# A change to a kernel

A Trainium2 kernel in raw Bass. Each change is traced through the code before it is run; then its result is given, and at the end why.

## The inputs

From the reference program:

~~~python
D_MODEL = 1024
BATCH = 1
SEQ = 256
DEPTH = 1
N_META = 16
S5_WIDTH = D_MODEL // 2
S5_GROUP = 16
S5_GROUPS = S5_WIDTH // S5_GROUP
S5_STATE = 64
DT_MIN = 1e-3
DT_MAX = 1e-1
M_HEADS = 4
M_DK = D_MODEL // 8
M_DV = D_MODEL // 4
M_QK_WIDTH = M_HEADS * M_DK
M_V_WIDTH = M_HEADS * M_DV
M_CHUNK = 64
CONV_WIDTH = 4
D_FF = 4 * D_MODEL
ALPHA = (2.0 * DEPTH) ** 0.25
BETA = (8.0 * DEPTH) ** -0.25
LN_EPS = 1e-5
IN_SIZES = (S5_WIDTH, M_QK_WIDTH, M_QK_WIDTH, M_V_WIDTH, M_V_WIDTH, M_HEADS, M_HEADS, D_MODEL, D_MODEL)
IN_WIDTH = sum(IN_SIZES)
F_GATE_OFFSET = S5_WIDTH + 2 * M_QK_WIDTH + 2 * M_V_WIDTH + M_HEADS
MIX_WIDTH = D_MODEL
MOBA_HEAD_DIM = 64
MOBA_WIDTH = MIX_WIDTH // 2
MOBA_HEADS = MOBA_WIDTH // MOBA_HEAD_DIM
MOBA_BLOCK = 256
MOBA_TOPK = 3
MOBA_Q_CHUNK = 64
GDN_HEAD_DIM = 128
GDN_WIDTH = MIX_WIDTH - MOBA_WIDTH
GDN_HEADS = GDN_WIDTH // GDN_HEAD_DIM
GDN_CONV = 4
GDN_CHUNK = 64
N_GROUPS = 4
EXPERTS_PER_GROUP = 8
EXPERT_TOPK = 2
RMS_EPS = 1e-6
def setup_inputs(seed=0):
    out = dict(first_inputs(seed))
    for name, value in second_inputs(seed + 1).items():
        if name != "x":
            out[name + "_2"] = value
    return out
def setup_inputs(seed=0):
    import zlib
    import numpy as np
    out = dict(_drawn_inputs(seed))
    spreads = {}
    factors = {'qk_conv_b': 4.526,
     's5_lambda_re': 8.0,
     's5_lambda_im': 5.262,
     's5_b_re': 3.906,
     's5_b_im': 4.082,
     's5_c_re': 3.799,
     's5_c_im': 3.537,
     'm_norm_g': 2.924,
     'final_norm_2': 2.859}
    for name, (base, spread) in spreads.items():
        noise = np.random.default_rng([zlib.crc32(name.encode()), seed]).standard_normal(out[name].shape)
        drawn = base * np.exp(spread * noise) if base else spread * noise
        out[name] = __import__('jax').numpy.asarray(drawn.astype(out[name].dtype))
    for name, factor in factors.items():
        out[name] = (out[name] * factor).astype(out[name].dtype)
    return out
~~~

## The kernel

This version passes the check below. Parts that the changes do not touch are left out, as marked.

~~~python
from contextlib import ExitStack
import math
import concourse.bass as bass
from concourse import mybir
FP32 = mybir.dt.float32
FP32R = mybir.dt.float32r
I32 = mybir.dt.int32
ALU = mybir.AluOpType
ACT = mybir.ActivationFunctionType
AX = mybir.AxisListType
P = 128
D = 1024
KT = D // P
SEQ = 256
META = 16
LEN = META + SEQ
TT = SEQ // P
CHUNK = 16
NCH = LEN // CHUNK
S5W, GRP, STATE = 512, 16, 64
NST = (S5W // GRP) * STATE // P
UT = S5W // P
HEADS, DK, DV = 4, 128, 256
# ... lines 24 to 27 left out
NE, EG, NG, EF = 32, 8, 4, 256
SLOTS = 4
# ... lines 30 to 39 left out
def stream_plan():
    plan = [("u", 0, 1)]
    plan += [("qk", i, 1) for i in range(2)]
    plan += [("v", i, 1) for i in range(2)]
    plan += [("o", i, 1) for i in range(2)]
    plan += [("g", i, 1) for i in range(3)]
    plan += [("glu", i, 2) for i in range(2)]
    plan += [("g", 3, 1)]
    plan += [("mout", i, 1) for i in range(2)]
    plan += [("wo", i, 1) for i in range(2)]
# ... lines 50 to 56 stand in the diff
    return plan
STREAM = stream_plan()
CHUNK_AT = {(n, i): at for at, (n, i, _) in enumerate(STREAM)}
def loaded_count(at):
    return 16 * sum(d for k, (_, _, d) in enumerate(STREAM[:at + 1]) if k % SLOTS == at % SLOTS)
def bank_plan():
    order = [("prow", 0), ("prow", 1)] + [("xT", t) for t in range(KT)] + [("lam", 0)]
    order += [("u", t) for t in range(UT)] + [("bT", 0), ("bT", 1), ("cT", 0), ("cT", 1)]
    order += [("bu", k) for k in range(2 * NST)]
    order += [("qk", t) for t in range(8)] + [("i", 0), ("f", 0)]
    order += [("v", k) for k in range(6)] + [("o", k) for k in range(4)]
    order += [("g", t) for t in range(8)]
    order += [("y", t) for t in range(UT)] + [("g", t) for t in range(8, 12)] + [("z", t) for t in range(KT)] + [("gm", 0)]
    for h in range(HEADS):
        order += [("ms", h), ("s", h)]
    order += [("h", k) for k in range(2 * HEADS)] + [("g", t) for t in range(12, 16)]
    order += [("oT", t) for t in range(KT)]
    order += [("ym", t) for t in range(KT)] + [("wo", k) for k in range(4)] + [("h1T", t) for t in range(KT)]
    first = plan_from(order, {})
    uses = {}
    for bank, _ in first.values():
        uses[bank] = uses.get(bank, 0) + 1
# ... lines 79 to 89 stand in the diff
    order += [("wout", k) for k in range(4)] + [("x3T", t) for t in range(KT)] + [("rt", 0), ("rt", 1), ("cum", 0), ("comb", 0)] + [("sT", b) for b in range(4)]
    second = plan_from(order, uses)
    return {**first, **second}
def plan_from(order, uses):
    uses, plan = dict(uses), {}
    for k, name in enumerate(order):
        bank = k % 8
        plan[name] = (bank, uses.get(bank, 0))
        uses[bank] = uses.get(bank, 0) + 1
    return plan
BANK = bank_plan()
def build(nc, a):
    ctx = ExitStack()
    with ctx:
# ... lines 104 to 109 left out
        S = Sems()
        ring = sb("weight_ring", [P, SLOTS, 4096])
        tokA = sb("tokA", [P, TT, D])
        tokB = sb("tokB", [P, TT, D])
        with nc.sbuf_tensor("split", [P, 15360], FP32R) as split:
            pass
        hT = sb("hT", [P, KT, LEN])
# ... lines 117 to 121 left out
        XR = sb("state_region", [P, 2 * NST * LEN])
# ... lines 123 to 126 left out
        ident = sb("ident", [P, P])
# ... lines 128 to 153 left out
        X = XR[:].rearrange("p (c i s n) -> p c i s n", c=2, i=NST, s=CHUNK)
# ... lines 155 to 176 left out
        bcL = XR[:, 4608:4608 + 2 * D].rearrange("p (c n) -> p c n", c=2)
# ... lines 178 to 190 left out
        def bank(*name):
            return ps[BANK[name][0]]
        def slot(name, i, cols):
            return ring[:, CHUNK_AT[name, i] % SLOTS, :].rearrange("p (k n) -> p k n", n=cols)
# ... lines 195 to 200 left out
        gz = vR[:, 1024:2048].rearrange("p (t n) -> p t n", t=TT)
# ... lines 202 to 205 left out
        Tm = convR[:, 0:1024].rearrange("p (q n) -> p q n", q=8)
        Tt = convR[:, 1024:2048].rearrange("p (q n) -> p q n", q=8)
# ... lines 208 to 236 left out
        mv = col(6)
# ... lines 238 to 247 left out
        comb = col(2 * NE)
# ... lines 249 to 254 left out
        def full(*name):
            return S[f"bank{BANK[name][0]}_full"], 1
        def filled(*name):
            return S[f"bank{BANK[name][0]}_full"], BANK[name][1] + 1
        def read(*name):
            return S[f"bank{BANK[name][0]}_read"], 1
        def drained(*name):
            return S[f"bank{BANK[name][0]}_read"], BANK[name][1] + 1
        @block.sync
        def _(sp):
            def w_rows(w, k0, nk, c0, nc_):
                return w[k0 * P:(k0 + nk) * P, c0:c0 + nc_].rearrange("(k p) n -> p k n", p=P)
            w_in, w2 = a["w_in"][0], a["w_in_2"][0]
            def dram(name, i):
# ... lines 269 to 289 left out
                if name == "gz":
                    return [w_rows(w2, 0, KT, C2_GZ, 512)]
                if name == "mv":
# ... lines 293 to 295 left out
            def chunk_used(at):
# ... lines 297 to 302 left out
                    return filled({"glu": "z", "mout": "ym"}.get(name, name), 4 * i + 3)
                if name == "v":
# ... lines 305 to 311 stand in the diff
                    sp.wait_ge(*chunk_used(at - SLOTS))
                srcs = dram(name, i)
                size = 4096 // len(srcs)
                for k, src in enumerate(srcs):
                    dst = ring[:, at % SLOTS, k * size:(k + 1) * size].rearrange("p (k n) -> p k n", n=512)
                    sp.dma_start(dst, src).then_inc(S[f"slot{at % SLOTS}_loaded"], 16)
# ... lines 318 to 345 left out
            def load_ffn(j, q):
                s = (base + q) % SLOTS
                sp.dma_start(ring[:, s, 0:2048].rearrange("p (k n) -> p k n", n=256),
                             wup[bass.ds(j, 1)].squeeze(0)).then_inc(S[f"slot{s}_loaded"], 16)
                sp.dma_start(ring[:, s, 2048:4096].rearrange("p (k n) -> p k n", n=D),
                             wdn[bass.ds(j, 1)].squeeze(0)).then_inc(S[f"slot{s}_loaded"], 16)
# ... lines 352 to 364 left out
            def load_gate_up(e, q):
                s = (base + 2 * q) % SLOTS
                for c, w in enumerate((wg, wu)):
                    sp.dma_start(ring[:, s, 2048 * c:2048 * c + 2048].rearrange("p (k n) -> p k n", n=EF),
                                 w[bass.ds(e, 1)].squeeze(0)).then_inc(S[f"slot{s}_loaded"], 16)
            def load_down(e, q):
                s = (base + 2 * q + 1) % SLOTS
                sp.dma_start(ring[:, s, 0:2048].rearrange("p (k n) -> p k n", n=D),
                             wd[bass.ds(e, 1)].squeeze(0)).then_inc(S[f"slot{s}_loaded"], 16)
# ... lines 374 to 393 left out
            for t in range(TT):
                sp.wait_ge(S["out_ready"], t + 1)
                sp.dma_start(a["out"][0, t * P:(t + 1) * P, :], tokB[:, t, :]).then_inc(S["out_written"], 16)
            sp.wait_ge(S["out_written"], 16 * TT)
        @block.tensor
        def _(pe):
            def free(*name):
                b, n = BANK[name]
                if n:
                    pe.wait_ge(S[f"bank{b}_read"], n)
                return ps[b]
            def arrived(name, i):
                at = CHUNK_AT[name, i]
                pe.wait_ge(S[f"slot{at % SLOTS}_loaded"], loaded_count(at))
# ... lines 408 to 411 left out
            def project_tok(o, w, xT, nk, n0, n1):
                for k in range(nk):
                    last = nc.tensor.matmul(o, xT[:, k, n0:n1], w[:, k, :], start=(k == 0), stop=(k == nk - 1))
                return last
            pe.wait_ge(S["const_ready"], 1)
            pe.wait_ge(S["prow_loaded"], PROW_DMAS * 16)
            for c, n in ((0, P), (1, NROW1)):
                o = free("prow", c)
                nc.tensor.transpose(o[:, 0:n], prow[0:n, c, :], ident[0:n, 0:n]).then_inc(*full("prow", c))
# ... lines 421 to 435 left out
            for t in range(UT):
                o = free("u", t)
                project_T(o[:, 0:LEN], slot("u", 0, 512), t * P, hT, KT, 0, LEN).then_inc(*full("u", t))
# ... lines 439 to 460 left out
            for t in range(8):
# ... lines 462 to 464 left out
                project_T(o[:, 0:LEN], slot("qk", t // 4, 512), (t % 4) * P, hT, KT, 0, LEN).then_inc(*full("qk", t))
# ... lines 466 to 473 left out
            for k in range(6):
# ... lines 475 to 478 left out
                project_tok(o[0:n1 - n0, :], slot("v", k // 3, 512), hT, KT, n0, n1).then_inc(*full("v", k))
            for k in range(4):
# ... lines 481 to 484 left out
                project_tok(o[:, :], slot("o", k // 2, 512), hT, KT, n0, n1).then_inc(*full("o", k))
# ... lines 486 to 580 left out
            pe.sem_inc(S["ffn_down"], 1)
# ... lines 582 to 615 left out
            for c, name in enumerate(("ga", "gb")):
                o = free(name, 0)
                for k in range(KT):
                    last = nc.tensor.matmul(o[0:GH, 0:SEQ], wif2[:, k, 4 * c:4 * c + 4], hT[:, k, 0:SEQ],
                                            start=(k == 0), stop=(k == KT - 1))
                last.then_inc(*full(name, 0))
            for t in range(12):
                if t % 4 == 0:
                    arrived("gqkv", t // 4)
                o = free("gqkv", t)
                project_T(o[:, 0:SEQ], slot("gqkv", t // 4, 512), (t % 4) * P, hT, KT, 0, SEQ)\
# ... lines 627 to 629 left out
            for m in range(TT):
                nc.tensor.transpose(o[:, 4 * m:4 * m + 4], rows[:, 3, m * P:(m + 1) * P], ident[0:GH, 0:GH])
                last = nc.tensor.transpose(o[:, 8 + 4 * m:12 + 4 * m], rows[:, 4, m * P:(m + 1) * P], ident[0:GH, 0:GH])
            last.then_inc(*full("Gc", 0))
            for t in range(8):
                if t % 4 == 0:
                    arrived("mqk", t // 4)
                o = free("mqk", t)
                project_T(o[:, 0:SEQ], slot("mqk", t // 4, 512), (t % 4) * P, hT, KT, 0, SEQ)\
                    .then_inc(*full("mqk", t))
            for t in range(4):
                pe.wait_ge(S["gsq_ready"], t + 1)
# ... lines 642 to 652 stand in the diff
                for h in range(GH):
                    last = nc.tensor.transpose(o[:, h * P:(h + 1) * P], gconv[:, 8 + h, m * P:(m + 1) * P], ident[:])
                last.then_inc(*full("vk", m))
# ... lines 656 to 667 left out
            def scores(h):
                b = MD * (h % 2)
                qh, kh = mq[b:b + MD, h // 2, :], mq[b:b + MD, 4 + h // 2, :]
                o = free("sc", h)
                nc.tensor.matmul(o[:, 0:P], qh[:, 0:P], kh[:, 0:P], start=True, stop=True)
                nc.tensor.matmul(o[:, P:P + SEQ], qh[:, P:SEQ], kh, start=True, stop=True).then_inc(*full("sc", h))
            def probs_T(h):
                pe.wait_ge(S["probs_ready"], h + 1)
                o = free("pT", h)
                for c in range(3):
                    last = nc.tensor.transpose(o[:, c * P:(c + 1) * P], pm[:, h % 2, c * P:(c + 1) * P], ident[:])
                last.then_inc(*full("pT", h))
            def attend(h):
                b = MD * (h % 2)
                pe.wait_ge(*drained("pT", h))
                o = free("av", h)
                w = pTs[:, h % 2, :]
                nc.tensor.matmul(o[b:b + MD, 0:SEQ], mval[:, 0, h * MD:(h + 1) * MD], w[:, 0:SEQ], start=True, stop=False)
                nc.tensor.matmul(o[b:b + MD, P:SEQ], mval[:, 1, h * MD:(h + 1) * MD], w[:, SEQ:SEQ + P],
                                 start=False, stop=True).then_inc(*full("av", h))
            def diag(h, m):
# ... lines 689 to 694 stand in the diff
                        pe.wait_ge(S["T_ready"], 2 * lv - 1 + half)
                    else:
                        pe.wait_ge(S["T_init"], 1)
                    o = free("X", lv, half)
                    for q in range(4):
                        h, m = 2 * half + q // 2, q % 2
                        last = nc.tensor.matmul(o[:, q * P:(q + 1) * P], diag(h, m), Tm[:, 4 * half + q, :],
                                                start=True, stop=True)
                    last.then_inc(*full("X", lv, half))
# ... lines 704 to 709 stand in the diff
                    for q in range(4):
                        g = 4 * half + q
                        last = nc.tensor.matmul(o[:, q * P:(q + 1) * P], Tt[:, g, :], Xb[:, g, :], start=True, stop=True)
                    last.then_inc(*full("Z", lv, half))
                    o = free("ZT", lv, half)
                    for q in range(4):
                        g = 4 * half + q
# ... lines 717 to 722 stand in the diff
            attend(MH - 1)
            pe.wait_ge(S["T_ready"], 2 * LEVELS)
            pe.wait_ge(*drained("vk", 1))
            o = free("U1", 0)
            for h in range(GH):
                last = nc.tensor.matmul(o[:, h * P:(h + 1) * P], Tt[:, 2 * h, :], vb[:, 0, h, :], start=True, stop=True)
# ... lines 729 to 736 left out
            for h in range(GH):
                last = nc.tensor.matmul(o[:, h * P:(h + 1) * P], Tt[:, 2 * h + 1, :], vb[:, 1, h, :], start=True, stop=True)
# ... lines 739 to 751 left out
            for b in range(2):
                o = free("obT", b)
                for q in range(4):
                    h, m = 2 * b + q // 2, q % 2
                    last = nc.tensor.transpose(o[:, q * P:(q + 1) * P], ob[:, m, h, :], ident[:])
                last.then_inc(*full("obT", b))
            pe.wait_ge(*drained("obT", 1))
            for k in range(4):
                if k % 2 == 0:
                    arrived("wout", k // 2)
                o = free("wout", k)
                project_tok(o[:, :], slot("wout", k // 2, 512), mix2T, KT, (k % 2) * P, (k % 2 + 1) * P)\
                    .then_inc(*full("wout", k))
            transposed("x3T", 4)
            for m in range(TT):
                o = free("rt", m)
                project_tok(o[:, 0:NG + NE], wr, hT, KT, m * P, (m + 1) * P).then_inc(*full("rt", m))
# ... lines 769 to 777 left out
            o = free("comb", 0)
# ... lines 779 to 782 left out
            last.then_inc(*full("comb", 0))
            for c in range(BLOCKS // 2):
                o = free("sT", c)
                for q in range(4):
                    last = nc.tensor.transpose(o[:, q * P:(q + 1) * P], ptok[:, q % 2, 2 * c + q // 2, :], ident[:])
                last.then_inc(*full("sT", c))
            pe.wait_ge(*drained("sT", BLOCKS // 2 - 1))
            def gather(b):
                for k in range(KT):
                    for m in range(TT):
                        last = nc.tensor.matmul(ps[6 + k // 4][:, (k % 4) * CAP:(k % 4 + 1) * CAP],
                                                tokB[:, m, k * P:(k + 1) * P], ptok[:, m, b, :],
                                                start=(m == 0), stop=(m == TT - 1))
# ... lines 796 to 804 left out
            def hidden_T(it, e):
                pe.wait_ge(S["hidden_ready"], it * EG + (e + 1))
                for k in range(2):
                    last = nc.tensor.transpose(ps[2 + e % 2][:, k * CAP:(k + 1) * CAP], hid[:, e % 2, k * P:(k + 1) * P],
                                               ident[:])
                last.then_inc(S["hidT_full"], 1)
            def down(it, e):
                if e == 0:
                    pe.wait_ge(S["yg_ready"], it + 1)
                pe.wait_ge(S["hidT_split"], it * EG + (e + 1))
                for k in range(2):
                    pe.wait_ge(S["dn_split"], it * (2 * EG) + (2 * e + k + 1))
                    for n in range(2):
                        last = three(ps[4 + n][:], lambda h: hidTs[:, e % 2, h, k * CAP:(k + 1) * CAP],
                                     lambda h: dns2[:, k, h, 512 * n:512 * n + 512],
                                     e == 0 and k == 0, e == EG - 1 and k == 1)
                    last.then_inc(S["dn_used"], 1)
# ... lines 822 to 829 left out
            def block_of_tokens(it, is_last):
                pe.wait_ge(S["xg_split"], it + 1)
                for e in range(EG):
# ... lines 833 to 835 left out
                    if e >= 2:
                        down(it, e - 2)
# ... lines 838 to 840 left out
                        put_back(0)
                    if e == 3:
# ... lines 843 to 852 stand in the diff
            block_of_tokens(turns, True)
            pe.wait_ge(S["yg_ready"], turns + 2)
# ... lines 855 to 860 left out
        def _(act):
            n_act = [0]
            def link(ins):
                n_act[0] += 1
                ins.then_inc(S["act_chain"], 1)
                act.wait_ge(S["act_chain"], n_act[0])
# ... lines 867 to 870 left out
            for t in range(TT):
                act.dma_start(tokA[:, t, :], a["x"][0, t * P:(t + 1) * P, :]).then_inc(S["x_loaded"], 16)
# ... lines 873 to 939 left out
            A(tokB[:], tokB[:], ACT.Sigmoid).then_inc(S["osig_ready"], 1)
            act.wait_ge(S["conv_ready"], 1)
            sig = rawR[:, 0:8 * LEN]
            A(sig, convR[:], ACT.Sigmoid).then_inc(S["silu_ready"], 1)
# ... lines 944 to 948 left out
            for t in range(KT):
# ... lines 950 to 952 left out
                A(zsig[:, t % 2, :], bank("z", t)[:, SEQ:2 * SEQ], ACT.Sigmoid).then_inc(S["zsig_ready"], 1)
# ... lines 954 to 970 left out
            def up_hi(it, q):
                s = (base + q) % SLOTS
                act.wait_ge(S[f"slot{s}_loaded"], it * 32 + (first[q % SLOTS] + 32 * (q // SLOTS)))
# ... lines 974 to 979 left out
            for t in range(KT):
                act.wait_ge(*filled("h1T", t))
                A(hT[:, t, 0:SEQ], bank("h1T", t)[:, 0:SEQ], ACT.Identity, bias=pcol[:, 1, 56 + t:57 + t],
                  scale=pcol[:, 1, 48 + t:49 + t]).then_inc(*read("h1T", t))
                act.wait_ge(*drained("h1T", t))
                A(xs[:, HI, t, :], hT[:, t, 0:SEQ], ACT.Copy).then_inc(S["x_hi"], 1)
# ... lines 986 to 1001 left out
                    relu_and_hi(it, q, True)
            for q in range(SLOTS):
# ... lines 1004 to 1011 stand in the diff
            def normed_T(name, c0):
                for t in range(KT):
                    act.wait_ge(*filled(name, t))
                    A(hT[:, t, 0:SEQ], bank(name, t)[:, 0:SEQ], ACT.Copy, scale=pcol[:, 1, c0 + t:c0 + t + 1])\
# ... lines 1016 to 1021 left out
            A(rows[:, 4, 0:SEQ], bank("gb", 0)[0:GH, 0:SEQ], ACT.Sigmoid).then_inc(*read("gb", 0))
# ... lines 1023 to 1036 left out
            for g in range(3):
                act.wait_ge(S["gpre_ready"], g + 1)
                A(gsig[:, 4 * g:4 * g + 4, :], gconv[:, 4 * g:4 * g + 4, :], ACT.Sigmoid).then_inc(S["gsilu_ready"], 1)
# ... lines 1040 to 1042 left out
            copy_mqk(2, 8)
            for t in range(4):
                act.wait_ge(*filled("nq", t))
# ... lines 1046 to 1054 stand in the diff
                act.wait_ge(S["dlog_ready"], h + 1)
                A(dec[:, h % 2, 0:384], dec[:, h % 2, 0:384], ACT.Exp).then_inc(S["dec_ready"], 1)
            def copy_X(lv, half):
                act.wait_ge(*filled("X", lv, half))
                A(Xb[:, 4 * half:4 * half + 4, :].rearrange("p q n -> p (q n)"), bank("X", lv, half)[:], ACT.Copy)\
                    .then_inc(*read("X", lv, half))
# ... lines 1061 to 1070 left out
            def copy_av(h):
                b = MD * (h % 2)
                act.wait_ge(*filled("av", h))
                A(mix2T[b:b + MD, h // 2, :], bank("av", h)[b:b + MD, 0:SEQ], ACT.Copy).then_inc(*read("av", h))
            for lv in range(LEVELS):
                copy_X(lv, 0)
                copy_X(lv, 1)
                if lv:
# ... lines 1079 to 1084 stand in the diff
            copy_av(MH - 1)
            act.wait_ge(*filled("U1", 0))
            A(U[:, 0, :, :].rearrange("p h n -> p (h n)"), bank("U1", 0)[:], ACT.Copy).then_inc(*read("U1", 0))
# ... lines 1088 to 1107 left out
            def hi_gate_up(it, e, i):
                s = (base + 2 * e) % SLOTS
                if i == 0:
                    act.wait_ge(S[f"slot{s}_loaded"], it * 128 + (first[2 * (e % 2)] + 32 * (e // 2)))
# ... lines 1112 to 1115 left out
            def hi_down(it, e):
                s = (base + 2 * e + 1) % SLOTS
                act.wait_ge(S[f"slot{s}_loaded"], it * 64 + (first[2 * (e % 2) + 1] + 16 * (e // 2)))
                for i in range(2):
                    act.wait_ge(S["dn_used"], it * (2 * EG) + (2 * e + i + 1))
                    A(dns2[:, i, HI, :], ring[:, s, i * D:(i + 1) * D], ACT.Copy).then_inc(S["dn_hi"], 1)
# ... lines 1122 to 1134 left out
            act.sem_inc(S["gu_used"], 4)
            act.sem_inc(S["dn_used"], 2)
# ... lines 1137 to 1141 left out
            def block_of_tokens(it, is_last):
                for e in range(EG):
                    more = not (is_last and e == EG - 1)
                    for i in range(4):
                        if i == 3:
                            act.wait_ge(S["gu_used"], it * (4 * EG) + (4 * e + 8))
                            A(sg[:, e % 2, :], ps[e % 2][:, 0:EF], ACT.Sigmoid).then_inc(S["sg_ready"], 1)
                        if more:
                            hi_gate_up(it, e + 1, i)
                    if e >= 1:
                        hi_hidden(it, e - 1)
# ... lines 1153 to 1161 stand in the diff
            with act.Fori(0, turns) as it:
                block_of_tokens(it, False)
            block_of_tokens(turns, True)
            mean_square(3)
        @block.vector
        def _(dve):
            V = nc.vector
            n_dve = [0]
            def step(ins):
                n_dve[0] += 1
                ins.then_inc(S["dve_chain"], 1)
            def settle():
                dve.wait_ge(S["dve_chain"], n_dve[0])
            def link(ins):
                step(ins)
                settle()
            def stt(out, in0, scalar, in1, op0, op1):
                return V.scalar_tensor_tensor(out=out, in0=in0, scalar=scalar, in1=in1, op0=op0, op1=op1)
            def layer_stats(rows_, k):
# ... lines 1181 to 1183 left out
                settle()
# ... lines 1185 to 1191 left out
                settle()
                link(V.reciprocal(rstd[:, 0:3] if len(rows_) == 3 else rstd[:, 0:2],
                                  std[:, 0:3] if len(rows_) == 3 else std[:, 0:2]))
            link(V.memset(mv, 1.0))
# ... lines 1196 to 1198 left out
            layer_stats([(tokA[:, 0, :], P), (tokA[:, 1, :], P), (meta, META)], 1)
            for m in range(TT):
                step(V.tensor_scalar(tokA[:, m, :], tokA[:, m, :], mv3[:, m, 0:1], rstd[:, m:m + 1],
                                     ALU.subtract, ALU.mult))
            settle()
# ... lines 1204 to 1211 left out
            V.tensor_tensor(zr.rearrange("p (a b) -> p a b", a=2), lre.rearrange("p (a b) -> p a b", a=2),
                            ldt[:].unsqueeze(2).broadcast_to([NST, 2, STATE]), ALU.mult).then_inc(S["zr_ready"], 1)
# ... lines 1214 to 1371 left out
            for h in range(HEADS):
                b = h % 2
                dve.wait_ge(*filled("ms", h))
                M = bank("ms", h)[:, 0:SEQ]
# ... lines 1376 to 1410 left out
            for k in range(2 * HEADS):
                h, m = k // 2, k % 2
                part = hm[:, m, h * DV:(h + 1) * DV]
# ... lines 1414 to 1416 left out
            V.tensor_tensor(hm, hm, tokB[:], ALU.mult).then_inc(S["gated_ready"], 1)
# ... lines 1418 to 1425 left out
            for k in range(4):
                m, n = k % 2, k // 2
                dve.wait_ge(*filled("wo", k))
                part = tokA[:, m, 512 * n:512 * n + 512]
                stt(part, part, ALPHA, bank("wo", k)[:], ALU.mult, ALU.add).then_inc(*read("wo", k))
            for k in range(4):
                dve.wait_ge(*drained("wo", k))
            def normalised(count, k):
# ... lines 1434 to 1443 left out
                settle()
# ... lines 1445 to 1455 left out
            for t in range(KT):
                dve.wait_ge(S["x_hi"], t + 1)
                lo(xs[:, LO, t, :], hT[:, t, 0:SEQ], xs[:, HI, t, :]).then_inc(S["x_split"], 1)
# ... lines 1459 to 1480 left out
            for m in range(TT):
                for n in range(2):
                    part = tokA[:, m, 512 * n:512 * n + 512]
                    step(V.tensor_tensor(part, part, ps[4 + 2 * m + n][:], ALU.add))
            settle()
# ... lines 1486 to 1496 stand in the diff
                for m in range(TT):
                    ins = V.tensor_scalar(tokB[:, m, :], tokA[:, m, :], rstd[:, m:m + 1], None, ALU.mult)
# ... lines 1499 to 1503 left out
            V.tensor_tensor_scan(rows[:, 3, 0:SEQ], rowone[:].broadcast_to([GH, SEQ]), rows[:, 1, 0:SEQ], 0.0, ALU.mult, ALU.add)\
                .then_inc(S["decay_rows_ready"], 1)
            for g in range(3):
                dve.wait_ge(*drained("gqkv", 4 * g + 3))
                for tap in range(4):
# ... lines 1509 to 1515 left out
                    settle()
            dve.wait_ge(*filled("Gc", 0))
            V.tensor_copy(gc, bank("Gc", 0)[:, 0:16]).then_inc(*read("Gc", 0))
            for g in range(3):
                dve.wait_ge(S["gsilu_ready"], g + 1)
                V.tensor_tensor(gconv[:, 4 * g:4 * g + 4, :], gconv[:, 4 * g:4 * g + 4, :], gsig[:, 4 * g:4 * g + 4, :],
                                ALU.mult).then_inc(S["gconv_ready"], 1)
            for q in range(8):
                step(V.tensor_copy(Tm[:, q, :], ident[:]))
                ins = V.tensor_copy(Tt[:, q, :], ident[:])
                ins.then_inc(S["T_init"], 1) if q == 7 else step(ins)
            for t in range(4):
                dve.wait_ge(*drained("nq", t))
                n2 = gsq[:, 2 * t:2 * t + 2, :]
# ... lines 1530 to 1538 stand in the diff
                for h in range(GH):
                    ins = V.tensor_scalar(vb[:, m, h, :], bank("vk", m)[:, h * P:(h + 1) * P],
                                          gc[:, 8 + 4 * m + h:9 + 4 * m + h], None, ALU.mult)
                    if h == GH - 1:
                        ins.then_inc(*read("vk", m))
                    else:
                        step(ins)
            for h in range(GH):
# ... lines 1547 to 1563 left out
                settle()
# ... lines 1565 to 1567 left out
                settle()
                V.tensor_tensor(aT[:, h, SEQ:384], aT[:, h, SEQ:384], stri[:], ALU.mult).then_inc(S["aT_ready"], 1)
            def logits(h):
                w, o, nm = pm[:, h % 2, :], bank("sc", h), nmax[:, 2 * (h % 2):2 * (h % 2) + 2]
                if h >= 2:
                    dve.wait_ge(*filled("pT", h - 2))
                dve.wait_ge(*filled("sc", h))
                step(stt(w[:, 0:P], o[:, 0:P], MD ** -0.5, negm[:], ALU.mult, ALU.add))
                step(V.tensor_scalar(w[:, P:SEQ], o[:, P:SEQ], MD ** -0.5, None, ALU.mult))
                stt(w[:, SEQ:384], o[:, SEQ:384], MD ** -0.5, negm[:], ALU.mult, ALU.add).then_inc(*read("sc", h))
                settle()
                dve.wait_ge(*drained("sc", h))
                step(V.tensor_reduce(nm[:, 0:1], w[:, 0:P], AX.X, ALU.max, negate=True))
                settle()
                V.tensor_reduce(nm[:, 1:2], w[:, P:384], AX.X, ALU.max, negate=True).then_inc(S["logits_ready"], 1)
            def probs(h):
# ... lines 1584 to 1586 left out
                step(V.tensor_scalar(w[:, 0:P], w[:, 0:P], prec[:, c:c + 1], None, ALU.mult))
                settle()
                V.tensor_scalar(w[:, P:384], w[:, P:384], prec[:, c + 1:c + 2], None, ALU.mult)\
# ... lines 1590 to 1595 stand in the diff
                    for name, M in (("Z", Tm), ("ZT", Tt)):
                        part = M[:, 4 * half:4 * half + 4, :]
                        dve.wait_ge(*filled(name, lv, half))
# ... lines 1599 to 1603 left out
                    step(V.tensor_tensor(Tm[:, 4 * half:4 * half + 4, :], Tm[:, 4 * half:4 * half + 4, :],
                                         Zm[:, 0:4, :], ALU.subtract))
                    settle()
                    V.tensor_tensor(Tt[:, 4 * half:4 * half + 4, :], Tt[:, 4 * half:4 * half + 4, :],
# ... lines 1608 to 1616 left out
            for m in range(TT):
# ... lines 1618 to 1621 left out
                ins = V.tensor_reduce(ss[:, 4 * m:4 * m + 4], Zm[:, 0:4, :], AX.X, ALU.add)
# ... lines 1623 to 1625 left out
            for m in range(TT):
                link(V.tensor_tensor(ob[:, m, :, :], ob[:, m, :, :],
                                     rstd[:, 4 * m:4 * m + 4].unsqueeze(2).broadcast_to([P, GH, GD]), ALU.mult))
                ins = V.tensor_tensor(ob[:, m, :, :].rearrange("p h n -> p (h n)"),
                                      ob[:, m, :, :].rearrange("p h n -> p (h n)"), gz[:, m, :], ALU.mult)
                ins.then_inc(S["ob_ready"], 1) if m else step(ins)
            for k in range(4):
                m, n = k % 2, k // 2
                dve.wait_ge(*filled("wout", k))
                part = tokA[:, m, 512 * n:512 * n + 512]
                V.tensor_tensor(part, part, bank("wout", k)[:], ALU.add).then_inc(*read("wout", k))
# ... lines 1637 to 1639 left out
            dve.sem_inc(S["res_ready"], 1)
            rms(4, 7)
            for m in range(TT):
# ... lines 1643 to 1656 left out
                V.tensor_reduce(ngmax, groups, AX.X, ALU.max, negate=True).then_inc(S["gmax_ready"], 1)
# ... lines 1658 to 1681 left out
            V.tensor_reduce(count[:, 0:1], o[:, 2 * NG:3 * NG], AX.X, ALU.max).then_inc(*read("cum", 0))
# ... lines 1683 to 1695 left out
            dve.wait_ge(*filled("comb", 0))
            V.tensor_copy(wslot, bank("comb", 0)[:, 0:BLOCKS * EG]).then_inc(*read("comb", 0))
            dve.wait_ge(*drained("comb", 0))
            def add_back(m, at):
                dve.wait_ge(S["put_back"], at + (m + 1))
                for n in range(2):
                    part = tokA[:, m, 512 * n:512 * n + 512]
# ... lines 1703 to 1705 left out
            dve.sem_inc(S["added_back"], 1)
# ... lines 1707 to 1712 left out
            def lo_down(it, e):
                for i in range(2):
                    dve.wait_ge(S["dn_hi"], it * (2 * EG) + (2 * e + i + 1))
                    lo(dns2[:, i, LO, :], ring[:, (base + 2 * e + 1) % SLOTS, i * D:(i + 1) * D], dns2[:, i, HI, :])\
                        .then_inc(S["dn_split"], 1)
# ... lines 1718 to 1728 left out
            def block_of_tokens(it, is_last):
                for e in range(EG):
# ... lines 1731 to 1746 left out
                        add_back(1, it * 2)
                    if e != 1:
                        lo_down(it, max(e - 1, 0))
# ... lines 1750 to 1758 stand in the diff
            for m in range(TT):
                add_back(m, turns * 2 + 2)
            dve.wait_ge(S["added_back"], turns * 2 + 5)
            dve.sem_inc(S["res_ready"], 1)
            rms(0, 8)
            settle()
            dve.wait_ge(S["bc_rows_loaded"], 112)
            for m in range(TT):
                V.tensor_tensor(tokB[:, m, :], tokB[:, m, :], bcL[:, 0, :], ALU.mult).then_inc(S["out_ready"], 1)
        @block.gpsimd
        def _(pool):
            G = nc.gpsimd
            n_pool = [0]
            def link(ins):
                n_pool[0] += 1
                ins.then_inc(S["pool_chain"], 1)
                pool.wait_ge(S["pool_chain"], n_pool[0])
            b_in = a["b_in"][0]
            link(G.memset(ident[:], 0.0))
            G.affine_select(out=ident[:], in_=ident[:], compare_op=ALU.not_equal, fill=1.0, base=0,
# ... lines 1779 to 1823 left out
            for m in range(TT):
                link(G.tensor_tensor(tokA[:, m, :], tokA[:, m, :], bc0[:, 0, :], ALU.mult))
                link(G.tensor_tensor(tokA[:, m, :], tokA[:, m, :], bc0[:, 1, :], ALU.add))
            pool.sem_inc(S["h0_ready"], 1)
# ... lines 1828 to 1840 left out
            pool.sem_inc(S["masks_ready"], 1)
            pool.wait_ge(S["bcvo_loaded"], 16)
            for k in range(6):
# ... lines 1844 to 1846 left out
                part = vaug[0:n, k % 3, 2 * c:2 * c + 2, 0:DV]
                G.tensor_tensor(part, part, bcvo[0:n, 0, 512 * c:512 * c + 512].rearrange("p (h n) -> p h n", h=2),
                                ALU.add).then_inc(S["v_biased"], 1)
            for k in range(4):
                c = k // 2
                pool.wait_ge(*drained("o", k))
                part = tokB[:, k % 2, 512 * c:512 * c + 512]
                G.tensor_tensor(part, part, bcvo[:, 1, 512 * c:512 * c + 512], ALU.add).then_inc(S["o_biased"], 1)
            pool.wait_ge(S["gated_ready"], 1)
            G.memset(zeros, 0.0).then_inc(S["zeros_ready"], 1)
            for c, v in enumerate((a["ln1_g"][0], a["ln1_b"][0])):
                pool.dma_start(bcL[:, c, :], v.partition_broadcast(P)).then_inc(S["bc_rows_loaded"], 16)
            pool.wait_ge(S["bc_rows_loaded"], 64)
            pool.wait_ge(S["xn_ready"], 2)
            for m in range(TT):
                link(G.tensor_tensor(tokA[:, m, :], tokB[:, m, :], bcL[:, 0, :], ALU.mult))
                link(G.tensor_tensor(tokA[:, m, :], tokA[:, m, :], bcL[:, 1, :], ALU.add))
                link(G.tensor_scalar(tokA[:, m, :], tokA[:, m, :], ALPHA, None, ALU.mult))
            pool.sem_inc(S["h1_ready"], 1)
            for c, v in enumerate((a["ln2_g"][0], a["ln2_b"][0])):
                pool.dma_start(bcL[:, c, :], v.partition_broadcast(P)).then_inc(S["bc_rows_loaded"], 16)
            pool.wait_ge(S["xn_ready"], 3)
            G.memset(graw[:, :, 0:3], 0.0).then_inc(S["pads_ready"], 1)
            pool.wait_ge(S["xn_ready"], 4)
            G.iota(iota, pattern=[[1, CAP]], base=0, channel_multiplier=0, allow_small_or_imprecise_dtypes=True)\
                .then_inc(S["iota_ready"], 1)
            G.memset(yg, 0.0).then_inc(S["yg_ready"], 1)
            G.memset(pcur, 0.0).then_inc(S["pcur_ready"], 1)
            pool.dma_start(bcL[:, 0, :], a["final_norm_2"].partition_broadcast(P)).then_inc(S["bc_rows_loaded"], 16)
# ... lines 1876 to 1894 left out
~~~

## The check

Each version is built for the chip and then run in the instruction-level simulator with its race detector on. The run must end, and the outputs must be finite and agree with the reference within bounds. A version can fail by a data race, a semaphore race, a deadlock, NaN or inf, wrong values, a read of memory that it has not written, or a refusal by the build. The simulator fills memory that was never written with NaN and refuses most reads of bytes that still belong to an earlier tile.

## Change 1, to the kernel above

~~~diff
--- before.py
+++ after.py
@@ -50,7 +50,7 @@
     plan += [("ffn", i, 2) for i in range(FF // 256)]
     plan += [("gqkv", i, 1) for i in range(3)]
     plan += [("mqk", i, 1) for i in range(2)]
-    plan += [("gz", 0, 1), ("mv", 0, 1)]
+    plan += [("mv", 0, 1), ("gz", 0, 1)]
     plan += [("wout", i, 1) for i in range(2)]
     for e in range(NE):
         plan += [("gu", e, 2), ("dn", e, 1)]
@@ -79,11 +79,11 @@
     order = [("x2T", t) for t in range(KT)] + [("ga", 0), ("gb", 0)] + [("gqkv", t) for t in range(12)]
     order += [("Gc", 0)] + [("mqk", t) for t in range(8)]
     order += [("nq", t) for t in range(4)]
-    order += [("gz", t) for t in range(2)] + [("mv", t) for t in range(2)] + [("vk", t) for t in range(2)]
+    order += [("mv", t) for t in range(2)] + [("vk", t) for t in range(2)]
     for h in range(GH):
         order += [("gb_", h), ("kk", h), ("qk_", h)]
     for lv in range(LEVELS):
-        order += [("X", lv, 0), ("X", lv, 1), ("sc", lv)] + ([("av", lv - 1)] if lv else [])
+        order += [("X", lv, 0), ("X", lv, 1), ("sc", lv)] + ([("av", lv - 1)] if lv else []) + ([("gz", lv)] if lv < 4 else [])
         order += [("Z", lv, 0), ("ZT", lv, 0), ("Z", lv, 1), ("ZT", lv, 1), ("pT", lv)]
     order += [("sc", MH - 1), ("av", MH - 2), ("pT", MH - 1), ("av", MH - 1)]
     order += [("U1", 0), ("AU", 0), ("U2", 0), ("O", 0), ("O", 1)] + [("obT", 0), ("obT", 1)]
@@ -305,7 +305,7 @@
                     return filled("v", 3 * i + 2)
                 if name in ("o", "wo", "wout"):
                     return filled(name, 2 * i + 1)
-                return filled(name, 1)
+                return filled(name, 3 if name == "gz" else 1)
             def load(name, i):
                 at = CHUNK_AT[name, i]
                 if at >= SLOTS:
@@ -642,11 +642,10 @@
                 o = free("nq", t)
                 nc.tensor.matmul(o[:, :], ones[:], gsq[:, 2 * t:2 * t + 2, :].rearrange("p t n -> p (t n)"),
                                  start=True, stop=True).then_inc(*full("nq", t))
-            for name, dst in (("gz", 0), ("mv", 0)):
-                arrived(name, 0)
-                for m in range(TT):
-                    o = free(name, m)
-                    project_tok(o[:, :], slot(name, 0, 512), hT, KT, m * P, (m + 1) * P).then_inc(*full(name, m))
+            arrived("mv", 0)
+            for m in range(TT):
+                o = free("mv", m)
+                project_tok(o[:, :], slot("mv", 0, 512), hT, KT, m * P, (m + 1) * P).then_inc(*full("mv", m))
             pe.wait_ge(S["gconv_ready"], 3)
             for m in range(TT):
                 o = free("vk", m)
@@ -689,6 +688,13 @@
                 return aT[:, h, 0:P] if m == 0 else aT[:, h, SEQ:SEQ + P]
             pe.wait_ge(S["aT_ready"], GH)
             pe.wait_ge(*drained("mv", 1))
+            def output_gate(o, r, k0, k1):
+                for k in range(k0, k1):
+                    last = nc.tensor.matmul(o[:, 0:256], hT[:, k, (r // 2) * P:(r // 2 + 1) * P],
+                                            slot("gz", 0, 512)[:, k, 256 * (r % 2):256 * (r % 2) + 256],
+                                            start=(k == 0), stop=(k == KT - 1))
+                return last
+            arrived("gz", 0)
             for lv in range(LEVELS):
                 for half in range(2):
                     if lv:
@@ -704,6 +710,9 @@
                 scores(lv)
                 if lv:
                     attend(lv - 1)
+                if lv < 4:
+                    o = free("gz", lv)
+                    output_gate(o, lv, 0, 4)
                 for half in range(2):
                     pe.wait_ge(*drained("X", lv, half))
                     o = free("Z", lv, half)
@@ -717,6 +726,8 @@
                         last = nc.tensor.matmul(o[:, q * P:(q + 1) * P], Xb[:, g, :], Tt[:, g, :], start=True, stop=True)
                     last.then_inc(*full("ZT", lv, half))
                 probs_T(lv)
+                if lv < 4:
+                    output_gate(bank("gz", lv), lv, 4, KT).then_inc(*full("gz", lv))
             scores(MH - 1)
             attend(MH - 2)
             probs_T(MH - 1)
@@ -843,10 +854,10 @@
                         pe.wait_ge(S["added_back"], it * 2 + 2)
                         put_back(1)
                 hidden_T(it, EG - 1)
-                down(it, EG - 2)
                 if not is_last:
                     pe.wait_ge(S["added_back"], it * 2 + 3)
                     gather(it + 1)
+                down(it, EG - 2)
                 down(it, EG - 1)
             with pe.Fori(0, turns) as it:
                 block_of_tokens(it, False)
@@ -1004,8 +1015,11 @@
                 relu_and_hi(turns - 1, q, q < SLOTS - 1)
             root(std[:, 0:2], mv3[:, 0:2, 1], eps5, 1.0, 4)
             def mean_square(k):
-                act.wait_ge(S["res_ready"], k)
+                if k > 1:
+                    act.wait_ge(S["res_ready"], k)
                 for m in range(TT):
+                    if k == 1:
+                        act.wait_ge(S["row_tile_ready"], m + 1)
                     A(tokB[:, m, :], tokA[:, m, :], ACT.Square, accum_out=ss[:, m:m + 1]).then_inc(S["act_sq"], 1)
                 act.wait_ge(S["act_sq"], TT * k)
                 A(std[:, 0:TT], ss[:, 0:TT], ACT.Sqrt, bias=eps6, scale=1.0 / D).then_inc(S["std_ready"], 1)
@@ -1046,9 +1060,6 @@
                 A(gsq[:, 2 * t:2 * t + 2, :].rearrange("p t n -> p (t n)"), bank("nq", t)[:], ACT.Sqrt, bias=eps6)\
                     .then_inc(*read("nq", t))
             for m in range(TT):
-                act.wait_ge(*filled("gz", m))
-                A(gz[:, m, :], bank("gz", m)[:], ACT.Sigmoid).then_inc(S["gzsig_ready"], 1)
-            for m in range(TT):
                 act.wait_ge(*filled("mv", m))
                 A(mval[:, m, :], bank("mv", m)[:], ACT.Copy).then_inc(*read("mv", m))
             for h in range(GH):
@@ -1079,6 +1090,10 @@
                     copy_av(lv - 1)
                 softmax(lv)
                 copy_pT(lv)
+                if lv < 4:
+                    act.wait_ge(*filled("gz", lv))
+                    A(gz[:, lv // 2, 256 * (lv % 2):256 * (lv % 2) + 256], bank("gz", lv)[:, 0:256], ACT.Sigmoid)\
+                        .then_inc(S["gzsig_ready"], 1)
             softmax(MH - 1)
             copy_av(MH - 2)
             copy_pT(MH - 1)
@@ -1153,9 +1168,9 @@
                     if e != 1:
                         hi_down(it, max(e - 1, 0))
                 hi_hidden(it, EG - 1)
-                hi_down(it, EG - 1)
                 if not is_last:
                     copy_gathered(it + 1)
+                hi_down(it, EG - 1)
                 act.wait_ge(S["dn_used"], it * (2 * EG) + (2 * EG + 2))
                 A(yg[:, 0:512], ps[4][:], ACT.Copy)
                 A(yg[:, 512:D], ps[5][:], ACT.Copy).then_inc(S["yg_ready"], 1)
@@ -1486,11 +1501,10 @@
             normalised(0, 4)
             dve.wait_ge(S["bc_rows_loaded"], 96)
             for m in range(TT):
-                step(V.tensor_tensor(tokA[:, m, :], tokB[:, m, :], bcL[:, 0, :], ALU.mult))
-            settle()
-            for m in range(TT):
-                ins = V.tensor_tensor(tokA[:, m, :], tokA[:, m, :], bcL[:, 1, :], ALU.add)
-                ins.then_inc(S["res_ready"], 1) if m else step(ins)
+                link(V.tensor_tensor(tokA[:, m, :], tokB[:, m, :], bcL[:, 0, :], ALU.mult))
+                V.tensor_tensor(tokA[:, m, :], tokA[:, m, :], bcL[:, 1, :], ALU.add).then_inc(S["row_tile_ready"], 1)
+            dve.wait_ge(S["row_tile_ready"], TT)
+            dve.sem_inc(S["res_ready"], 1)
             def rms(count, k):
                 dve.wait_ge(S["std_ready"], k)
                 link(V.reciprocal(rstd[:, 0:2], std[:, 0:2]))
@@ -1530,9 +1544,6 @@
                 link(V.reciprocal(n2, n2))
                 stt(gconv[:, 2 * t:2 * t + 2, :], gconv[:, 2 * t:2 * t + 2, :], GD ** -0.5 if t < 2 else 1.0, n2,
                     ALU.mult, ALU.mult).then_inc(S["gnorm_ready"], 1)
-            for m in range(TT):
-                dve.wait_ge(S["gzsig_ready"], m + 1)
-                V.tensor_tensor(gz[:, m, :], gz[:, m, :], bank("gz", m)[:], ALU.mult).then_inc(*read("gz", m))
             dve.wait_ge(*drained("Gc", 0))
             for m in range(TT):
                 dve.wait_ge(*filled("vk", m))
@@ -1590,6 +1601,10 @@
                     .then_inc(S["probs_ready"], 1)
             dve.wait_ge(S["masks_ready"], 1)
             for lv in range(LEVELS):
+                if 1 <= lv < 5:
+                    dve.wait_ge(S["gzsig_ready"], lv)
+                    part = gz[:, (lv - 1) // 2, 256 * ((lv - 1) % 2):256 * ((lv - 1) % 2) + 256]
+                    V.tensor_tensor(part, part, bank("gz", lv - 1)[:, 0:256], ALU.mult).then_inc(*read("gz", lv - 1))
                 logits(lv)
                 for half in range(2):
                     m4 = lvl[:, lv, :].unsqueeze(1).broadcast_to([P, 4, P])
@@ -1750,9 +1765,9 @@
                 V.tensor_copy(pcur, pslot[:, bass.ds(it, 1), :].rearrange("p b n -> p (b n)"))\
                     .then_inc(S["pcur_ready"], 1)
                 lo_hidden(it, EG - 1)
-                lo_down(it, EG - 1)
                 if not is_last:
                     lo_gathered(it + 1)
+                lo_down(it, EG - 1)
             with dve.Fori(0, turns) as it:
                 block_of_tokens(it, False)
             block_of_tokens(turns, True)
~~~

### Trace

1. Hunks in order.
- `stream_plan`: `mv` now precedes `gz`, swapping two ring slots.
- `bank_plan`: two `gz` entries before `mv` go; four `("gz", lv)` entries join levels 0 to 3, so later names shift.
- `chunk_used`: `gz` is used up at `filled("gz", 3)`.
- Tensor: the `gz` projection moves into the level loop as `output_gate`, halves of the K sum around Z/ZT; `gather(it + 1)` moves ahead of `down(it, EG - 2)`.
- Scalar: `mean_square(1)` waits per tile on `row_tile_ready`; the `gz` sigmoid moves to the end of a level; `copy_gathered` precedes `hi_down(it, EG - 1)`.
- Vector: norm scale and bias per tile; the `gz` product moves to the head of levels 1 to 4; `lo_gathered` precedes `lo_down`.

2. Banks of the second plan, `k % 8`, taking LEVELS = 7, MH = 8, GH = 4 (constants left out; GH = GDN_HEADS = 4, MH = 8). x2T 0-7, ga/gb 8-9, gqkv 10-21, Gc 22, mqk 23-30, nq 31-34, mv 35-36, vk 37-38, the gb_/kk/qk_ triples 39-50.
- Level 0: X 51, 52, sc 53, gz 54, Z 55, ZT 56, Z 57, ZT 58, pT 59.
- Level 1: X 60, 61, sc 62, av 63, gz 64, then 65-69.
- gz2 is 74 and gz3 is 84.
So gz sits in banks 6, 0, 2, 4. PE issues `scores`, `attend`, `gz`, Z/ZT, `probs_T`, which matches the plan order.

3. Does the opening of Z/ZT groups inside the open gz group clear its partial sum? The Trainium skill's PSUM page says a first matmul clears written-bits over its own bank. In level 0 the gz group is in bank 6 and the groups between are in 7, 0, 1, 2 and 3. In level 1 gz is in 0 and the others in 1 to 5. The same spacing holds at 74 and 84. `start=(k == 0)` fires only in the first call and `stop=(k == KT - 1)` only in the second, so the sum of 8 products is whole.

4. Who empties a gz bank, and can that deadlock? The next users of those banks are 62, 72, 82 and 92: sc1, sc2, sc3, sc4. `scores(1)` therefore waits on DVE's `.then_inc(*read("gz", lv - 1))`, done at the head of level 1. DVE there waits `gzsig_ready >= 1`; ACT gives it after `copy_pT(0)` and `filled("gz", 0)`; PE fills after `probs_T(0)`. None of these needs PE's level 1. X10 and X11 are issued before sc1 and need banks 4 and 5, drained by ACT's X01 copy and DVE's sc0 read. Middle trip, level 2: gz1 in bank 0 is read by DVE before `logits(2)`, and sc2 comes after. Last, level 4: `1 <= lv < 5` reads gz3 and sc4 proceeds. No cycle.

5. Predecessors of the gz banks: 46 is kk2, and 56, 66, 76 are ZT00, ZT10, ZT20, read by DVE in the prior level. `free` waits for each count, so one bank has one live group and the read increments of different engines stay serial.

6. Shapes. `r // 2` is the token tile, `r % 2` the 256-column half. ACT writes `gz[:, lv // 2, 256 * (lv % 2)...]` and DVE uses `(lv - 1)` likewise. All four pieces cover [P, 2, 512]. The product has one PSUM input and one SBUF input, which is legal. Is the product visible to DVE's later `gz[:, m, :]` read at `ob`? Its increment is `bank_read`, not the chain; but sc4 waits for gz3's read and DVE waits `filled("sc", 4)`, so every product is covered long before.

7. Weights. Let mv be at a-1, gz at a, wout at a+1 and a+2, gu0 at a+3, dn0 at a+4. gu0 reuses mv's slot after `filled("mv", 1)`, and dn0 reuses gz's slot after `filled("gz", 3)`, the last K half of level 3. `arrived("gz", 0)` computes its count from STREAM. The wout chunks reuse the mqk slots, so nothing the levels need queues behind gz. `hT` is next rewritten, in the printed lines, by `normed_T` for x3T, after wout. Views that alias `hT` or `vR` are among the omitted lines.

8. Norm. `link` orders the multiply before the add per tile. ACT's Square of tile 0 overwrites `tokB[:, 0, :]` after `row_tile_ready >= 1`, while DVE reads tile 1 only. `dve.wait_ge(S["row_tile_ready"], TT)` precedes `dve.sem_inc(S["res_ready"], 1)`, so the sequencer's increment follows completion and later res_ready counts stay. `row_tile_ready` appears nowhere else in print.

9. Expert loop, EG = 8, it = 0. PE: `hidden_T(7)`, gather(1) waiting `added_back >= 3`, down(6), down(7). ACT: `hi_hidden(7)`, `copy_gathered(1)`, `hi_down(7)` waiting dn_used 15 and 16. The initial 2 plus downs 0 to 6 give 16, so it needs down(6), which needs hidT_split 7 and dn_split 14, both produced in the e = 7 trip on DVE. `added_back` 3 comes from `add_back(1, ...)` inside the e loop. `lo_gathered(1)` waits on ACT's copy, which waits on gather only. No loop of waits. Gather uses banks 6 and 7, the downs 4 and 5. The gathered operand is rewritten after gather, behind this block's gate and up matmuls in PE order, as far as the printed loop shows.

10. Tail shift: levels 4 to 6 run 90-116, sc7 117, pT7 119, O 124-125, obT 126-127, wout 128-131, x3T 132-139, rt 140-141, cum 142, comb 143, sT 144-147. So comb moves from bank 5 to bank 7, where `gather` writes by raw index. Is DVE's `wslot` copy ordered before gather(0)? PE prints only `drained("sT", BLOCKS // 2 - 1)`, and the readers of sT are omitted. DVE does wait `drained("comb", 0)` and then `dve.sem_inc(S["added_back"], 1)`; the in-loop gather rule `it * 2 + 3` at it = -1 gives exactly 1, which fits a guard on gather(0). Its call is in omitted lines, so no fault is shown and none is excluded. The sT banks 0 to 3 are next written by gate/up and `hidden_T`, after the drain wait.

11. Weighing: bank rotation, the split accumulation, slot reuse, the norm handshake and the expert reorder all close on printed lines. The riskiest new access in print is DVE's late read of gz banks, closed by `free("sc", lv)` waiting on that read. The residual doubt is comb in bank 7 against the first gather, a possible race. The forecast is a pass.

Verdict before the run: it passes the check (chance of passing: 73 in 100).

### Result

The version failed with a data race.

~~~text
PsumBankConflict: PSUM bank conflict (core 0): PE WRITE(bank7) and the earlier DVE READ(bank7) both use PSUM bank 7, partitions 0-31, and nothing orders them: the earlier instruction is DVE instruction #975 and engine PE is only synchronized with DVE instructions through #974.
Prior Instruction I-6773 : DVE TensorCopy wait:S[bank7_full]>=36 out=[dt.float32@state_region_set+3328:[[8704, 128], [1, 64]]] in=[dt.float32@bank7_set:[[512, 128], [1, 64]]]  update:S[bank7_read]++1
Current Instruction I-2677 :  PE Matmult out=[dt.float32@bank7_set:[[512, 128], [1, 128]]] in=[dt.float32@state_region_set+1024:[[8704, 128], [1, 128]], dt.float32@tokB_set+512:[[2048, 128], [1, 128]]] start_tensor_calc=True stop_tensor_calc=False tile_size=(128, 128) tile_position=(0, 0) 
~~~

## Trying a fix

Step 10 found it: `comb` now sits in bank 7. DVE #975 is the `wslot` copy at `bank7_full` 36; PE, ordered through #974, has reached `tokB` column 512, k = 4, in `gather`, its first write to bank 7. PE must wait for `drained("comb", 0)`; DVE's earlier `cum` read in bank 6 is then covered too.

~~~diff
--- before.py
+++ after.py
@@ -799,4 +799,5 @@
                 last.then_inc(*full("sT", c))
             pe.wait_ge(*drained("sT", BLOCKS // 2 - 1))
+            pe.wait_ge(*drained("comb", 0))
             def gather(b):
                 for k in range(KT):
~~~

The added wait counts the increment attached to the `wslot` copy, so every later raw write to bank 7 follows it. The copy waits only for `comb`, which PE fills before the `sT` transposes, so no cycle appears. No bank or count moves. The remaining risk is a second fault in the reordered expert loop or in omitted readers of the `rt` and `sT` banks; the printed waits make that unlikely. Chance of passing: 86 in 100.

The patched version passed the check.

The pass confirms that the missing PE wait on `comb`'s reader was the fault; the patched version was not run on a chip. It is a cure: the added wait takes the copy's own increment and keeps every hunk of the change. It gives up only the freedom of `gather(0)` to start before that copy ends. No run tested the expert reorder or any other hunk alone.

## Why change 1 failed

The rule that decides is the check's bank rule, and the Trainium skill's PSUM page agrees: a TensorE write and a VectorE read on one bank and quadrant at once raise PSUM_COLLISION, and the reader mostly gets wrong data. Before the change `sT` 0 and 1 were the last tenants of `gather`'s two banks, and `comb` was outside them. On a chip the result can be wrong when the two overlap; it was not run there.

The trace in hindsight. Step 10 found the fault and then let it go, because "the in-loop gather rule `it * 2 + 3` at it = -1 gives exactly 1, which fits a guard on gather(0)". No printed PE line makes that wait for the first gather. The call of `gather(0)` is among the left-out lines; the message shows that it ran without an order after the copy. The formula was stretched to a trip the loop never runs, and the message refutes it: such a wait would have ordered PE after the copy, since DVE waits `drained("comb", 0)` before `dve.sem_inc(S["added_back"], 1)`.

Step 11 then made `gz` the riskiest access and left `comb` as residual doubt. Its claim that the bank rotation closes on printed lines is false, because no printed wait of PE covers the reader of `comb` in its new bank. The indices recounted in steps 4 and 5 and the `dn_used` sums of step 9 hold.

To carry over. When a change alters the length of a rotating PSUM bank plan, list the new last tenant of every bank that later code addresses by raw index, and find what orders that tenant's reader before the first raw write, by a direct wait or through a chain of waits.
